# A change to a kernel

A Trainium2 kernel in raw Bass. Each change is traced through the code before it is run; then its result is given, and at the end why.

## The inputs

From the reference program:

~~~python
D_MODEL = 1024
BATCH = 1
SEQ = 1024
DEPTH = 1
GRID_W = 64
D_MIX = D_MODEL
D_CONV = D_MIX // 2
D_ATTN = D_MIX - D_CONV
HEAD_DIM = 64
N_HEADS = D_ATTN // HEAD_DIM
CONV_WIDTH = 31
NA_ROWS = 8
NA_COLS = 16
D_FF = -(-8 * D_MODEL // (3 * 256)) * 256
D_IN = 2 * D_CONV + 3 * D_ATTN
EPS = 1e-6
CHUNK = 64
POOL_WIDTH = D_MODEL // 2
POOL_WINDOWS = (2, 4, 8, 16)
N_POOL_GROUPS = len(POOL_WINDOWS)
POOL_GROUP = POOL_WIDTH // N_POOL_GROUPS
SB_WIDTH = D_MODEL - POOL_WIDTH
SB_HEAD_DIM = 64
SB_HEADS = SB_WIDTH // SB_HEAD_DIM
Q_BLOCK = 128
D_FF_2 = 4 * D_MODEL
PLE_DIM = 256
IN_WIDTH = POOL_WIDTH + 3 * SB_WIDTH
_drawn_inputs = setup_inputs
def setup_inputs(seed=0):
    out = dict(first_inputs(seed))
    for name, value in second_inputs(seed + 1).items():
        if name != "x":
            out[name + "_2"] = value
    return out
def setup_inputs(seed=0):
    import zlib
    import numpy as np
    out = dict(_drawn_inputs(seed))
    spreads = {}
    factors = {'norm1_g': 4.86,
     'q_norm_g': 8.0,
     'k_norm_g': 8.0,
     'rpb': 5.461,
     'dw_bias': 10.656,
     'conv_ln_g': 18.336,
     'conv_ln_b': 17.838,
     'norm2_g': 3.87,
     'pool_scale_2': 21.576,
     'g_ple_2': 19.654,
     'g_mix_pre_2': 8.0,
     'g_sb_2': 8.0,
     'g_mix_post_2': 8.0,
     'g_mlp_pre_2': 8.0,
     'g_mlp_post_2': 8.0}
    for name, (base, spread) in spreads.items():
        noise = np.random.default_rng([zlib.crc32(name.encode()), seed]).standard_normal(out[name].shape)
        drawn = base * np.exp(spread * noise) if base else spread * noise
        out[name] = __import__('jax').numpy.asarray(drawn.astype(out[name].dtype))
    for name, factor in factors.items():
        out[name] = (out[name] * factor).astype(out[name].dtype)
    return out
~~~

## The kernel

This version passes the check below. Parts that the changes do not touch are left out, as marked.

~~~python
import concourse.bass as bass
from concourse import mybir
from contextlib import ExitStack
T = 1024
D = 1024
P = 128
KD = D // P
H2 = T // 2
EPS = 1e-6
GRID_W, ROWS, NA_ROWS, NA_COLS = 64, 16, 8, 16
HEADS, DH = 8, 64
TAPS = 31
PADT = TAPS // 2
FF1, FF2 = 2816, 4096
G = 4
NG1, TAIL = FF1 // P // G, FF1 // P % G
NG2 = FF2 // P // G
MASKED = -1.0e30
WINDOWS = (2, 4, 8, 16)
U_GLU = 0
U_QKV = U_GLU + 8
U_OUT = U_QKV + 12
U_FF = U_OUT + 8
U_TAIL = U_FF + NG1 * 3 * G
U_POOL = U_TAIL + 2 * TAIL + 4
U_QKV2 = U_POOL + 4
U_OUT2 = U_QKV2 + 12
U_MLP = U_OUT2 + 8
U_PLEP = U_MLP + NG2 * 2 * G
U_PLEG = U_PLEP + 4
U_END = U_PLEG + 8
class Chain:
    def __init__(self, eng, sem):
        self.eng, self.sem, self.base, self.local, self.i, self.per = eng, sem, 0, 0, None, 0
    def __call__(self, ins):
        ins.then_inc(self.sem, 1)
        self.local += 1
        return self.local
    def wait(self, mark=None):
        mark = self.local if mark is None else mark
        value = self.base + mark
        self.eng.wait_ge(self.sem, value if self.i is None else self.i * self.per + value)
    def enter(self, i, per):
        self.base, self.local, self.i, self.per = self.base + self.local, 0, i, per
    def leave(self, turns):
        assert self.local == self.per, (self.local, self.per)
        self.base, self.local, self.i = self.base + turns * self.per, 0, None
def key_rows(rp):
    first = [min(max(r - NA_ROWS // 2, 0), ROWS - NA_ROWS) for r in (2 * rp, 2 * rp + 1)]
    return first[0], first[1] + NA_ROWS - first[0]
def sb_tiles():
    out = []
    for h in range(2):
        for half in range(2):
            for b in range(4 * half + 3, -1, -1):
                lo = max(0, b * P - half * H2)
                out.append((h, half, b, lo, H2 - lo))
    return out
GAINS = (("norm1", 8), ("norm2", 8), ("g_mix_pre", 8), ("g_mix_post", 8), ("g_mlp_pre", 8),
         ("g_mlp_post", 8), ("g_ple", 8), ("q_g", 1), ("k_g", 1), ("dw_bias", 4), ("ln_g", 4),
         ("ln_b", 4), ("pool_scale", 4), ("g_sb", 4))
def up32(n):
    return -(-n // 32) * 32
def gains_at():
    at, out = 0, {}
    for name, n in GAINS:
        out[name] = at
        at += n
    return out
def program(nc, x, w_glu, w_qkv, w_out, w_ff, w_ffd, w_tail, w_taild, gains, taps, rpb,
            p_t, w_in2, w_pool, w_out2, w_mlp, w_mlpd, w_plep, w_pleg, out):
    f32, f32r = mybir.dt.float32, mybir.dt.float32r
    ALU, ACT = mybir.AluOpType, mybir.ActivationFunctionType
    ctx = ExitStack()
    with ctx:
        base = 16512
        def at(name, shape, offset, dt=f32):
            return nc.alloc_sbuf_tensor_at(name, shape, dt, offset=base + offset)
        def sem(name):
            return ctx.enter_context(nc.semaphore(name))
        KB32 = 4 * KD * T
        X = at("residual", [P, KD, T], 0)
        INH = at("input_hi", [P, KD, T], KB32, f32r)
        INL = at("input_lo", [P, KD, T], 2 * KB32, f32r)
        QK0 = 3 * KB32
        R2 = 4 * KB32
        W0 = 5 * KB32
        RAW = at("weight_raw", [P, 2, 1024], W0)
        WH = at("weight_hi", [P, 2, 1024], W0 + 8192, f32r)
        WL = at("weight_lo", [P, 2, 1024], W0 + 16384, f32r)
        S0 = W0 + 24576
        RS = at("token_scale", [P, T], S0)
        SQ = at("squares", [P, T], S0 + 4096)
        TA = at("work_a", [P, T], S0 + 8192)
        TB = at("work_b", [P, T], S0 + 12288)
        TC = at("work_c", [P, T], S0 + 16384)
        C0 = S0 + 20480
        IDENT = at("identity", [P, P], C0)
        MEAN = at("mean_all", [P, P], C0 + 512)
        MEANH = at("mean_head", [P, P], C0 + 1024)
        NGAIN = gains.shape[1]
        GN = at("gains_sb", [P, NGAIN], C0 + 1536)
        TP = at("taps_sb", [P, 4, TAPS], C0 + 1536 + up32(4 * NGAIN))
        C1 = C0 + 1536 + up32(4 * NGAIN) + up32(16 * TAPS)
        EPSC = at("eps_col", [P, 2], C1)
        ZERO = at("zero_col", [P, 1], C1 + 64)
        GS = at("qk_gain", [P, 2], C1 + 32)
        UP = at("glu_padded", [P, 4, T + 2 * PADT], 0)
        UW = 4 * (T + 2 * PADT)
        U4 = up32(4 * UW)
        BT = [at(f"bias_table{i}", [P, 16, GRID_W], U4 + 4096 * i) for i in range(2)]
        BI = at("bias_inner", [P, 9, GRID_W], U4 + 8192)
        SB = [at(f"scores{i}", [P, 9 * GRID_W], U4 + 8192 + 2304 * (i + 1)) for i in range(2)]
        ST = at("softmax_stats", [P, 3, 16], U4 + 8192 + 3 * 2304)
        OC = [at(f"attn_out{c}", [P, T], up32(c * UW)) for c in range(4)]
        QH, QL, KH, KL = (at(n, [P, T], QK0 + 4096 * i, f32r)
                          for i, n in enumerate(("q_hi", "q_lo", "k_hi", "k_lo")))
        V = at("v_tokens", [P, 8, P], QK0 + 16384)
        PT = [at(f"probs_t{i}", [P, 5, P], QK0 + 20480 + 2560 * i) for i in range(2)]
        Y = at("conv_out", [P, 4, T], R2)
        NEG = at("masked_tile", [P, T], R2 + 16384)
        HH = at("hidden_hi", [P, G, T], R2, f32r)
        HL = at("hidden_lo", [P, G, T], R2 + 16384, f32r)
        UB = at("pool_u", [P, 4, T], R2)
        OB = [at(f"sb_out{c}", [P, T], QK0 + 16384 + 4096 * c) for c in range(4)]
        V2 = at("v2_tokens", [P, 8, P], R2 + 16384)
        NTRI = at("minus_tri", [P, P], R2 + 20480)
        NONE = at("minus_ones", [P, P], R2 + 20992)
        NMASK = at("diag_masked", [P, P], R2 + 21504)
        KEEP = at("diag_keep", [P, P], R2 + 22016)
        WP = at("w_pool_sb", [P, 4, P], R2 + 22528)
        EX = [at(f"sb_e{i}", [P, H2], R2 + 24576 + 2048 * i) for i in range(2)]
        SP_ = [at(f"sb_softplus{i}", [P, H2], R2 + 28672 + 2048 * i) for i in range(2)]
        RUN = at("sb_running", [P, H2], S0 + 4096)
        AW = at("sb_weights", [P, H2], S0 + 6144)
        MM = at("branch_out", [P, KD, T], QK0)
        PPH = at("ple_in_hi", [P, 2, T], R2, f32r)
        PPL = at("ple_in_lo", [P, 2, T], R2 + 8192, f32r)
        GL = at("gate_lo", [P, KD, T], QK0, f32r)
        EMB = at("embedding", [P, KD, T], KB32)
        PPF = at("ple_in", [P, 2, T], R2 + 16384)
        PS = ctx.enter_context(nc.psum_tensor("ps", [P, 8, H2], f32))
        def bank(b, n=2):
            return PS[:, b:b + n, :].rearrange("p b t -> p (b t)")
        names = """w_loaded0 w_loaded1 w_hi w_split unit_done bank_free consts_ready gains_in x_in0 x_in1 x_in2 x_in3
            split_hi split_lo sq_ready sq_added mean_done ln_exp scale_ready
            glu_sig qk_sq norm_sum qk_y0 qk_scaled qk_hi qk_lo v_tr v_ready
            neg_ready neg_out table_out bt_in0 bt_in1 bi_ready scores_done scores_max probs_done probs_scaled
            pt_done pt_sb pv_done head_done conv_out_done attn_out_done
            ln_in ln_mean ln_cent ln_sq ln_ssq ln_var ln_y0 ln_norm ln_silu mix_hi mix_lo
            aux_free ff_silu ff_h ff_hi ff_lo ff_acc
            act_chain dve_chain pool_chain
            sb_const sb_z sb_abs sb_lse sb_sp sb_cum sb_exp sb_pv sb_o sb_osq sb_osum
            sb_o0 sb_on pool_d pool_y pool_done q2_hi q2_lo v2_tr v2_ready pool_w_in
            post_sq post_y0 post_rs post_x
            ple_p_in ple_hi ple_lo ple_sig ple_out stored""".split()
        s = {n: sem(n) for n in names}
        block = ctx.enter_context(nc.Block())
        pool_, act_, dve_ = nc.gpsimd, nc.scalar, nc.vector
        g_of = gains_at()
        def g(name, k=0):
            return GN[:, g_of[name] + k:g_of[name] + k + 1]
        BD = nc.dram_tensor("bias_tables", [HEADS, P, 16 * GRID_W], f32).ap()
        N_TABLE_DMAS = 2 * (HEADS + NA_COLS - 1)
        @block.sync
        def _(sp):
            def load_unit(u, slot, src, width=1024):
                if not isinstance(u, int) or u >= 2:
                    sp.wait_ge(s["w_split"], u - 1)
                sp.dma_start(RAW[:, slot, 0:width], src).then_inc(s[f"w_loaded{slot}"], 16)
            def load_units(u0, w, n, width=1024):
                with sp.Fori(0, n // 2) as i:
                    for slot in range(2):
                        load_unit(i * 2 + u0 + slot, slot, w[bass.ds(i * 2 + slot, 1), :, :]
                                  .rearrange("u p n -> (u p) n"), width)
# ... lines 176 to 236 left out
        def _(pool):
# ... lines 238 to 252 left out
            pool_.memset(EPSC[:, 1:2], EPS).then_inc(s["consts_ready"], 1)
            def split(u, slot, turn, width=1024):
                pool.wait_ge(s[f"w_loaded{slot}"], turn)
                if not isinstance(u, int) or u >= 2:
                    pool.wait_ge(s["unit_done"], u - 1)
                raw = RAW[:, slot, 0:width]
                pool_.tensor_tensor(WH[:, slot, 0:width], raw, ZERO[:].to_broadcast([P, width]), ALU.add).then_inc(s["w_hi"], 1)
                pool.wait_ge(s["w_hi"], u + 1)
                pool_.tensor_tensor(WL[:, slot, 0:width], raw, WH[:, slot, 0:width].bitcast(f32),
                                    ALU.subtract).then_inc(s["w_split"], 1)
            def splits(u0, n, width=1024):
                with pool.Fori(0, n // 2) as i:
                    for slot in range(2):
                        split(i * 2 + (u0 + slot), slot, i * 16 + 8 * u0 + 16, width)
# ... lines 267 to 288 left out
        def _(pe):
# ... lines 290 to 305 left out
            def mean(mat, src, b, signal):
                for h in range(2):
                    last = mm(PS[:, b + h, :], mat[:], src[:, h * H2:(h + 1) * H2], start=True, stop=True)
                last.then_inc(s[signal], 1)
            def inputs(hi0, lo0):
                def ready(k):
                    pe.wait_ge(s["split_hi"], hi0 + k + 1)
                    pe.wait_ge(s["split_lo"], lo0 + k + 1)
                return ready
# ... lines 315 to 324 left out
            for c in range(4):
# ... lines 326 to 344 left out
                for b in range(8):
                    last = nc.tensor.transpose(PS[:, 4 + b // 4, (b % 4) * P:(b % 4 + 1) * P],
                                               TC[:, b * P:(b + 1) * P], IDENT[:])
                last.then_inc(s["v_tr"], 1)
                pe.wait_ge(s["bank_free"], u + 3)
                def scores(n):
                    h, rp = n // 8, n % 8
                    ks, nk = key_rows(rp)
                    lo = DH * h
                    if n == 0:
                        pe.wait_ge(s["qk_hi"], 2 * c + 2)
                        pe.wait_ge(s["qk_lo"], 2 * c + 2)
                    else:
                        pe.wait_ge(s["scores_max"], 16 * c + n)
                    for q, k_, step in ((QH, KH, 0), (QH, KL, 1), (QL, KH, 2)):
                        for b, w in ((0, 512), (1, nk * GRID_W - 512)):
                            if w:
                                last = mm(PS[:, 2 + b, 0:w], q[lo:lo + DH, rp * P:(rp + 1) * P],
                                          k_[lo:lo + DH, ks * GRID_W + b * 512:ks * GRID_W + b * 512 + w],
                                          start=(step == 0), stop=(step == 2))
                    last.then_inc(s["scores_done"], 1)
                def turn(n):
                    _, nk = key_rows(n % 8)
                    pe.wait_ge(s["probs_scaled"], 16 * c + n + 1)
                    if n:
                        pe.wait_ge(s["pt_sb"], 16 * c + n)
                    else:
                        pe.wait_ge(s["v_ready"], c + 1)
                    for b in range(5 if nk == 9 else 4):
                        w = P if b < 4 else GRID_W
                        last = nc.tensor.transpose(PS[0:w, 4 + b // 4, (b % 4) * P:(b % 4 + 1) * P],
                                                   SB[n % 2][:, b * P:b * P + w], IDENT[:])
                    last.then_inc(s["pt_done"], 1)
                def values(n):
                    h, rp = n // 8, n % 8
                    ks, nk = key_rows(rp)
                    pe.wait_ge(s["pt_sb"], 16 * c + n + 1)
                    if n == 0 and c:
                        pe.wait_ge(s["attn_out_done"], c)
                    nb = 5 if nk == 9 else 4
                    for b in range(nb):
                        w = P if b < 4 else GRID_W
                        last = mm(PS[DH * h:DH * (h + 1), 6 + rp // 4, (rp % 4) * P:(rp % 4 + 1) * P],
                                  V[0:w, ks // 2 + b, DH * h:DH * (h + 1)], PT[n % 2][0:w, b, :],
                                  start=(b == 0), stop=(b == nb - 1), skip_group_check=True)
                    last.then_inc(s["pv_done"], 1)
                scores(0)
                for n in range(16):
                    if n < 15:
                        scores(n + 1)
                    turn(n)
                    if n:
                        values(n - 1)
                values(15)
            pe.wait_ge(s["ln_in"], 1)
            mean(MEAN, TA, 0, "ln_mean")
            pe.wait_ge(s["ln_ssq"], 4)
            mean(MEAN, TA, 2, "ln_var")
            pe.wait_ge(s["aux_free"], 1)
            for j in range(8):
                u = U_OUT + j
                if j >= 4:
                    pe.wait_ge(s["bank_free"], u - 3)
                elif j == 3:
                    pe.wait_ge(s["attn_out_done"], 4)
                def mix_ready(k):
                    pe.wait_ge(s["mix_hi"], k + 1)
                    pe.wait_ge(s["mix_lo"], k + 1)
                unit(u, j % 2, 2 * (j % 4), k_ready=mix_ready if j == 0 else None)
            def scale_sum(squares):
                pe.wait_ge(s["sq_added"], squares)
                mean(MEAN, SQ, 6, "mean_done")
            def scale_left(n):
                pe.wait_ge(s["scale_ready"], n)
            pe.wait_ge(s["bank_free"], U_FF)
            scale_sum(2 * KD)
            def ff_group(i, u0, n_h, up, split0, first=False, ready=None, scale=0):
                for j in range(up * n_h):
                    u = i * (up * G + G) + (u0 + j)
# ... lines 424 to 426 left out
                    else:
                        pe.wait_ge(s["bank_free"], u - 3)
                    if first and j == 3:
                        scale_left(scale)
                    unit(u, j % 2, 2 * (j % 4), k_ready=ready if (first and j == 0) else None)
                for m in range(4):
                    u = i * (up * G + G) + (u0 + up * n_h + m)
                    if up * n_h >= 4 and m < 2:
                        pe.wait_ge(s["bank_free"], u - m - (2 if m == 0 else 0))
                    else:
                        pe.wait_ge(s["bank_free"], u - 1)
                    def hidden(k):
                        pe.wait_ge(s["ff_hi"], i * n_h + (split0 + k + 1))
                        pe.wait_ge(s["ff_lo"], i * n_h + (split0 + k + 1))
# ... lines 441 to 453 left out
            for j in range(4):
# ... lines 455 to 458 left out
                for h in range(2):
                    last = mm(PS[:, 6 + h, :], WP[:, j, :], UB[:, j, h * H2:(h + 1) * H2], start=True, stop=True)
                last.then_inc(s["pool_y"], 1)
            pe.wait_ge(s["pool_done"], 4)
            pe.wait_ge(s["sb_const"], 1)
            tile = 0
            for c in range(4):
                u = U_QKV2 + 3 * c
                pe.wait_ge(s["bank_free"], u - 1)
                if c:
                    pe.wait_ge(s["sb_exp"], tile)
                for j in range(3):
                    pe.wait_ge(s["bank_free"], u + j - 1)
# ... lines 472 to 475 left out
                for b in range(8):
                    last = nc.tensor.transpose(PS[:, 4 + b // 4, (b % 4) * P:(b % 4 + 1) * P],
                                               TC[:, b * P:(b + 1) * P], IDENT[:])
                last.then_inc(s["v2_tr"], 1)
                pe.wait_ge(s["q2_hi"], 2 * c + 2)
                pe.wait_ge(s["q2_lo"], 2 * c + 2)
                pe.wait_ge(s["bank_free"], u + 3)
                tiles = sb_tiles()
                def z_tile(n):
                    h, half, b, lo, w = tiles[n]
                    r = DH * h
                    if n >= 4:
                        pe.wait_ge(s["sb_exp"], c * len(tiles) + n - 3)
                    for q, k_, step in ((QH, KH, 0), (QL, KH, 1), (QH, KL, 2)):
                        last = mm(PS[:, n % 4, lo:], k_[r:r + DH, b * P:(b + 1) * P],
                                  q[r:r + DH, half * H2 + lo:(half + 1) * H2],
                                  start=(step == 0), stop=(step == 2), skip_group_check=True)
                    last.then_inc(s["sb_z"], 1)
                def cum_tile(n):
                    h, half, b, lo, w = tiles[n]
                    diag = b * P >= half * H2
                    pe.wait_ge(s["sb_sp"], c * len(tiles) + n + 1)
                    if diag:
                        mm(PS[:, n % 4, lo:lo + P], IDENT[:], NMASK[:], start=False, stop=False,
                           skip_group_check=True)
                    if b < 4 * half + 3:
                        mm(PS[:, n % 4, lo:], NONE[:], RUN[:, lo:], start=False, stop=False,
                           skip_group_check=True)
                    mm(PS[:, n % 4, lo:], NTRI[:], SP_[n % 2][:, lo:], start=False, stop=True,
                       skip_group_check=True).then_inc(s["sb_cum"], 1)
                def pv_tile(n):
                    h, half, b, lo, w = tiles[n]
                    pe.wait_ge(s["sb_exp"], c * len(tiles) + n + 1)
                    if n == 0:
                        pe.wait_ge(s["v2_ready"], c + 1)
                        if c:
                            pe.wait_ge(s["sb_on"], c)
                    mm(PS[DH * h:DH * (h + 1), 6 + half, lo:], V2[:, b, DH * h:DH * (h + 1)],
                       AW[:, lo:], start=(b == 4 * half + 3), stop=(b == 0),
                       skip_group_check=True).then_inc(s["sb_pv"], 1)
                z_tile(0)
                z_tile(1)
                for n in range(len(tiles)):
                    if n + 2 < len(tiles):
                        z_tile(n + 2)
                    cum_tile(n)
                    if n:
                        pv_tile(n - 1)
                pv_tile(len(tiles) - 1)
                tile += len(tiles)
                pe.wait_ge(s["sb_osq"], c + 1)
                mean(MEANH, TA, 4, "sb_osum")
            for j in range(8):
                u = U_OUT2 + j
                if j >= 4:
                    pe.wait_ge(s["bank_free"], u - 3)
                elif j == 0:
                    pe.wait_ge(s["sb_exp"], tile)
                elif j == 2:
                    pe.wait_ge(s["sb_on"], 4)
                def mix_ready(k):
                    pe.wait_ge(s["mix_hi"], 8 + k + 1)
                    pe.wait_ge(s["mix_lo"], 8 + k + 1)
# ... lines 539 to 549 left out
                def p_ready(k):
                    pe.wait_ge(s["ple_hi"], k + 1)
                    pe.wait_ge(s["ple_lo"], k + 1)
# ... lines 553 to 566 left out
        def _(act):
            chain = Chain(act, s["act_chain"])
            copy = lambda out, in_, scale=1.0: act_.activation(out, in_, ACT.Copy, scale=scale)
            lnexp = "natural_log_exp_and_others"
            sq_count = [0]
            def square(src, dst):
                n = sq_count[0]
                if n >= 2:
                    act.wait_ge(s["sq_added"], n - 1)
                act_.activation(dst, src, ACT.Square).then_inc(s["sq_ready"], 1)
                sq_count[0] += 1
            def first_guess(ps, dst, wait, value, signal, scale=1.0):
                act.wait_ge(s[wait], value)
                act_.preload_act_table_set(lnexp)
                chain(act_.activation(dst, ps, ACT.Ln, bias=EPSC[:, 0:1], scale=scale))
                chain.wait()
                act_.activation(dst, dst, ACT.Exp, scale=-0.5).then_inc(s[signal], 1)
            def hi(k, src, gain):
                act_.activation(INH[:, k, :], src, ACT.Identity, scale=gain).then_inc(s["split_hi"], 1)
            act.wait_ge(s["gains_in"], 32)
            act.wait_ge(s["consts_ready"], 1)
# ... lines 588 to 615 left out
            for c in range(4):
                act.wait_ge(s["bank_free"], 2 * c + 1)
                act_.activation(TB[:], TA[:], ACT.Sigmoid).then_inc(s["glu_sig"], 1)
                if c == 1:
                    bias_windows()
            for c in range(4):
                for j, t in ((0, TA), (1, TB)):
                    act.wait_ge(s["bank_free"], U_QKV + 3 * c + j + 1)
                    if c or j:
                        act.wait_ge(s["qk_scaled"], 2 * c + j)
                    act_.activation(SQ[:], t[:], ACT.Square).then_inc(s["qk_sq"], 1)
                    first_guess(bank(4), SQ[:], "norm_sum", 2 * c + j + 1, "qk_y0")
                    act.wait_ge(s["qk_scaled"], 2 * c + j + 1)
# ... lines 629 to 638 left out
                    def exps(m):
                        wm = key_rows(m % 8)[1] * GRID_W
                        act.wait_ge(s["scores_max"], 16 * c + m + 1)
                        act_.activation(SB[m % 2][:, 0:wm], SB[m % 2][:, 0:wm], ACT.Exp, scale=-1.0,
                                        bias=ST[:, 0, m:m + 1], accum_out=ST[:, 1, m:m + 1])\
                            .then_inc(s["probs_done"], 1)
# ... lines 645 to 658 left out
            for c in range(4):
                act.wait_ge(s["ln_cent"], c + 1)
                if c >= 2:
                    act.wait_ge(s["ln_ssq"], c - 1)
                act_.activation((TB, TC)[c % 2][:], Y[:, c, :], ACT.Square).then_inc(s["ln_sq"], 1)
            first_guess(bank(2), RS[:], "ln_var", 1, "ln_y0", scale=2.0)
            def mix_hi(k, src):
                copy(INH[:, k, :], src).then_inc(s["mix_hi"], 1)
# ... lines 667 to 676 left out
            def squares_of(u0, signal="bank_free"):
                for k in range(KD):
                    act.wait_ge(s[signal], u0 + k + 1)
                    square(X[:, k, :], (TA, TB)[k % 2][:])
            def next_input(name, u_done, wait=None):
                act.wait_ge(s["unit_done"], u_done)
                for k in range(KD):
                    if wait:
                        wait(k)
                    hi(k, X[:, k, :], g(name, k))
# ... lines 687 to 689 left out
            def ff_hi(i, u0, n_h, up, h0):
                for n in range(n_h):
                    act.wait_ge(s["bank_free"], i * (up * G + G) + (u0 + up * n + 1))
                    if up == 2:
                        act_.activation(TB[:], TA[:], ACT.Silu).then_inc(s["ff_silu"], 1)
                    else:
                        act_.activation(TB[:], TA[:], ACT.Square).then_inc(s["ff_silu"], 1)
                    if up == 2:
                        act.wait_ge(s["ff_h"], i * n_h + (h0 + n + 1))
# ... lines 699 to 707 left out
            def two_chunks(u0, name):
                for m in range(4):
                    act.wait_ge(s["bank_free"], u0 + m + 1)
                    for k in (2 * m, 2 * m + 1):
                        square(X[:, k, :], (TA, TB)[k % 2][:])
                        hi(k, X[:, k, :], g(name, k))
            two_chunks(U_TAIL + 2 * TAIL, "g_mix_pre")
            first_guess(bank(6), RS[:], "mean_done", 3, "ln_exp")
            act_.preload_act_table_set(lnexp)
            tiles = sb_tiles()
            for c in range(4):
                for j in range(2):
                    act.wait_ge(s["bank_free"], U_QKV2 + 3 * c + j + 1)
                    if c:
                        act.wait_ge(s["sb_z"], c * len(tiles))
                    copy((QH, KH)[j][:], (TA, TB)[j][:]).then_inc(s["q2_hi"], 1)
                act.wait_ge(s["v2_tr"], c + 1)
                if c:
                    act.wait_ge(s["sb_pv"], c * len(tiles))
                copy(V2[:, :, :].rearrange("p b d -> p (b d)"), bank(4)).then_inc(s["v2_ready"], 1)
                def lse(n):
                    h, half, b, lo, w = tiles[n]
                    act.wait_ge(s["sb_z"], c * len(tiles) + n + 1)
                    if n >= 2:
                        act.wait_ge(s["sb_sp"], c * len(tiles) + n - 1)
                    e = EX[n % 2][:, lo:]
                    chain(act_.activation(e, PS[:, n % 4, lo:], ACT.Abs))
                    chain.wait()
                    chain(act_.activation(e, e, ACT.Exp, scale=-1.0))
                    chain.wait()
                    act_.activation(e, e, ACT.Ln, bias=1.0).then_inc(s["sb_lse"], 1)
                lse(0)
                for n in range(len(tiles)):
                    h, half, b, lo, w = tiles[n]
                    if n + 1 < len(tiles):
                        lse(n + 1)
                    act.wait_ge(s["sb_cum"], c * len(tiles) + n + 1)
                    if n:
                        act.wait_ge(s["sb_pv"], c * len(tiles) + n)
                    act_.activation(AW[:, lo:], PS[:, n % 4, lo:], ACT.Exp).then_inc(s["sb_exp"], 1)
                act.wait_ge(s["sb_pv"], (c + 1) * len(tiles))
                chain(copy(OB[c][:], bank(6)))
                chain.wait()
                act_.activation(TA[:], OB[c][:], ACT.Square).then_inc(s["sb_osq"], 1)
                first_guess(bank(4), TB[:], "sb_osum", c + 1, "sb_o0")
            for c in range(4):
                if c == 0:
                    act.wait_ge(s["unit_done"], U_OUT2)
                    act.wait_ge(s["pool_done"], 4)
                mix_hi(c, UB[:, c, :])
            for c in range(4):
                act.wait_ge(s["sb_on"], c + 1)
                mix_hi(4 + c, OB[c][:])
            for k in range(KD):
                act.wait_ge(s["bank_free"], U_OUT2 + k + 1)
                square(MM[:, k, :], (TA, TB)[k % 2][:])
            first_guess(bank(6), RS[:], "mean_done", 4, "ln_exp")
            def after_residual(x0, name):
                for k in range(KD):
                    act.wait_ge(s["post_x"], x0 + k + 1)
                    square(X[:, k, :], (TA, TB)[k % 2][:])
                    hi(k, X[:, k, :], g(name, k))
# ... lines 770 to 786 left out
            for k in range(KD):
                act.wait_ge(s["bank_free"], U_PLEG + k + 1)
                act_.activation((TA, TB)[k % 2][:], (TA, TB)[k % 2][:], ACT.Sigmoid).then_inc(s["ple_sig"], 1)
        @block.vector
        def _(dve):
            chain = Chain(dve, s["dve_chain"])
            stt, tt, ts = dve_.scalar_tensor_tensor, dve_.tensor_tensor, dve_.tensor_scalar
            added = [0]
            def add_square():
                n = added[0]
                dve.wait_ge(s["sq_ready"], n + 1)
                if n % KD:
                    dve.wait_ge(s["sq_added"], n)
                t = (TA, TB)[n % 2]
                if n % KD == 0:
                    dve_.tensor_copy(SQ[:], t[:]).then_inc(s["sq_added"], 1)
                else:
                    tt(SQ[:], SQ[:], t[:], ALU.add).then_inc(s["sq_added"], 1)
                added[0] += 1
            def refine(ps, y0, scale=1.0):
                chain(stt(ps, ps, EPS / scale, y0, ALU.add, ALU.mult))
                chain.wait()
                chain(stt(ps, ps, -0.5 * scale, y0, ALU.mult, ALU.mult))
                chain.wait()
                return stt(y0, ps, 1.5, y0, ALU.add, ALU.mult)
            def lo(k, src, gain=1.0):
                stt(INL[:, k, :], src, gain, INH[:, k, :].bitcast(f32), ALU.mult, ALU.subtract)\
                    .then_inc(s["split_lo"], 1)
            def scale_from(n):
                dve.wait_ge(s["ln_exp"], n)
                refine(bank(6), RS[:]).then_inc(s["scale_ready"], 1)
                dve.wait_ge(s["scale_ready"], n)
# ... lines 819 to 825 left out
            for c in range(4):
                dve.wait_ge(s["unit_done"], 2 * c + 1)
                if c:
                    dve.wait_ge(s["glu_sig"], c)
                tt(TA[:], bank(4 * (c % 2)), RS[:], ALU.mult).then_inc(s["bank_free"], 1)
                dve.wait_ge(s["bank_free"], 2 * c + 1)
                dve.wait_ge(s["unit_done"], 2 * c + 2)
                tt(TC[:], bank(4 * (c % 2) + 2), RS[:], ALU.mult).then_inc(s["bank_free"], 1)
                dve.wait_ge(s["bank_free"], 2 * c + 2)
                dve.wait_ge(s["glu_sig"], c + 1)
# ... lines 836 to 839 left out
            def conv(c, first, last):
                for t in range(first, last):
                    src = UP[:, c, t:t + T]
                    if t == 0:
                        ins = ts(Y[:, c, :], src, TP[:, c, 0:1], g("dw_bias", c), ALU.mult, ALU.add)
                    else:
                        ins = stt(Y[:, c, :], src, TP[:, c, t:t + 1], Y[:, c, :], ALU.mult, ALU.add)
                    if t == TAPS - 1:
                        ins.then_inc(s["conv_out_done"], 1)
                        dve.wait_ge(s["conv_out_done"], c + 1)
                    else:
                        chain(ins)
                        chain.wait()
            for c in range(4):
                u = U_QKV + 3 * c
                def evac(j, t):
                    dve.wait_ge(s["unit_done"], u + j + 1)
                    tt(t[:], bank(2 * ((u + j) % 2)), RS[:], ALU.mult).then_inc(s["bank_free"], 1)
                    dve.wait_ge(s["bank_free"], u + j + 1)
                def normed(j, t):
                    dve.wait_ge(s["qk_y0"], 2 * c + j + 1)
                    chain(refine(bank(4), SQ[:]))
                    chain.wait()
                    stt(t[:], t[:], GS[:, j:j + 1], SQ[:], ALU.mult, ALU.mult).then_inc(s["qk_scaled"], 1)
                    dve.wait_ge(s["qk_scaled"], 2 * c + j + 1)
                    dve.wait_ge(s["qk_hi"], 2 * c + j + 1)
                    hi_ = (QH, KH)[j][:].bitcast(f32)
                    tt((QL, KL)[j][:], t[:], hi_, ALU.subtract).then_inc(s["qk_lo"], 1)
                def probs(m):
                    w = key_rows(m % 8)[1] * GRID_W
                    dve.wait_ge(s["probs_done"], 16 * c + m + 1)
                    chain(dve_.reciprocal(ST[:, 2, m:m + 1], ST[:, 1, m:m + 1]))
                    chain.wait()
                    ts(SB[m % 2][:, 0:w], SB[m % 2][:, 0:w], ST[:, 2, m:m + 1], None, ALU.mult)\
                        .then_inc(s["probs_scaled"], 1)
# ... lines 875 to 882 left out
                normed(1, TB)
                for n in range(16):
                    h, rp = 2 * c + n // 8, n % 8
                    ks, nk = key_rows(rp)
                    w = nk * GRID_W
                    if rp == 0:
                        dve.wait_ge(s[f"bt_in{h % 2}"], 16 * (h // 2 + 1))
                        chain(dve_.tensor_copy(BI[:], BT[h % 2][:, 3:12, :]))
                        chain.wait()
                        chain(dve_.memset(BI[0:GRID_W, 8, :], MASKED))
                        chain(dve_.memset(BI[GRID_W:P, 0, :], MASKED))
                        chain.wait()
                    first = ks - 2 * rp + NA_ROWS - 1
                    bias = BI[:] if nk == 9 else BT[h % 2][:, first:first + nk, :]
                    dve.wait_ge(s["scores_done"], 16 * c + n + 1)
                    if n >= 2:
                        dve.wait_ge(s["pt_done"], 16 * c + n - 1)
                    dve_.tensor_tensor_reduce(
                        out=SB[n % 2][:, 0:w], in0=bank(2)[:, 0:w], in1=bias.rearrange("p r c -> p (r c)"),
                        scale=-1.0, scalar=3.0e38, op0=ALU.add, op1=ALU.min,
                        accum_out=ST[:, 0, n:n + 1]).then_inc(s["scores_max"], 1)
                    if n:
                        probs(n - 1)
                    conv(c, 11 + n, 12 + n)
                probs(15)
                conv(c, 27, TAPS)
            chain(tt(TA[:], Y[:, 0, :], Y[:, 1, :], ALU.add))
            chain.wait()
            chain(tt(TA[:], TA[:], Y[:, 2, :], ALU.add))
            chain.wait()
            tt(TA[:], TA[:], Y[:, 3, :], ALU.add).then_inc(s["ln_in"], 1)
            dve.wait_ge(s["ln_mean"], 1)
            for c in range(4):
                stt(Y[:, c, :], bank(0), -2.0, Y[:, c, :], ALU.mult, ALU.add).then_inc(s["ln_cent"], 1)
            for c in range(4):
                dve.wait_ge(s["ln_sq"], c + 1)
                t = (TB, TC)[c % 2]
                if c == 0:
                    dve_.tensor_copy(TA[:], t[:]).then_inc(s["ln_ssq"], 1)
                else:
                    dve.wait_ge(s["ln_ssq"], c)
                    tt(TA[:], TA[:], t[:], ALU.add).then_inc(s["ln_ssq"], 1)
            dve.wait_ge(s["ln_y0"], 1)
            refine(bank(2), RS[:], scale=2.0).then_inc(s["aux_free"], 1)
            dve.wait_ge(s["aux_free"], 1)
            for c in range(4):
                tt(Y[:, c, :], Y[:, c, :], RS[:], ALU.mult).then_inc(s["ln_norm"], 1)
            def mix_lo(k, src, n0):
                dve.wait_ge(s["mix_hi"], n0 + k + 1)
                tt(INL[:, k, :], src, INH[:, k, :].bitcast(f32), ALU.subtract).then_inc(s["mix_lo"], 1)
            for k in range(KD):
                mix_lo(k, Y[:, k, :] if k < 4 else OC[k - 4][:], 0)
            for k in range(KD):
                dve.wait_ge(s["unit_done"], U_OUT + k + 1)
                dve.wait_ge(s[f"x_in{k // 2}"], 32)
                tt(X[:, k, :], bank(2 * (k % 4)), X[:, k, :], ALU.add).then_inc(s["bank_free"], 1)
                if k:
                    add_square()
            add_square()
            for k in range(KD):
                dve.wait_ge(s["split_hi"], KD + k + 1)
                lo(k, X[:, k, :], g("norm2", k))
            scale_from(2)
            def ff_lo(i, u0, n_h, up, h0, target, ff_first=False, after=None):
                per = up * G + G
                for n in range(n_h):
                    b = 4 * (n % 2) if up == 2 else 2 * (n % 4)
                    dve.wait_ge(s["unit_done"], i * per + (u0 + up * n + 1))
                    if not (ff_first and n == 0):
                        dve.wait_ge(s["ff_silu"], i * n_h + (h0 + n))
                        dve.wait_ge(s["ff_lo"], i * n_h + (h0 + n))
                    if up == 2:
                        tt(TA[:], bank(b), RS[:], ALU.mult).then_inc(s["bank_free"], 1)
                        dve.wait_ge(s["bank_free"], i * per + (u0 + up * n + 1))
                        dve.wait_ge(s["unit_done"], i * per + (u0 + up * n + 2))
                        tt(TC[:], bank(b + 2), RS[:], ALU.mult).then_inc(s["bank_free"], 1)
                        dve.wait_ge(s["bank_free"], i * per + (u0 + up * n + 2))
                        dve.wait_ge(s["ff_silu"], i * n_h + (h0 + n + 1))
                        tt(TC[:], TC[:], TB[:], ALU.mult).then_inc(s["ff_h"], 1)
                        dve.wait_ge(s["ff_h"], i * n_h + (h0 + n + 1))
                        src = TC
# ... lines 964 to 968 left out
                    dve.wait_ge(s["ff_hi"], i * n_h + (h0 + n + 1))
                    tt(HL[:, n, :], src[:], HH[:, n, :].bitcast(f32), ALU.subtract).then_inc(s["ff_lo"], 1)
                for m in range(4):
                    dve.wait_ge(s["unit_done"], i * per + (u0 + up * n_h + m + 1))
                    for c in range(2):
# ... lines 974 to 977 left out
                        else:
                            ins = tt(dst, src, dst, ALU.add)
                        if c == 0:
                            ins.then_inc(s["ff_acc"], 1)
                        else:
                            ins.then_inc(s["bank_free"], 1)
            def tail_lo():
                for m in range(4):
                    for k in (2 * m, 2 * m + 1):
                        add_square()
                        dve.wait_ge(s["split_hi"], 2 * KD + k + 1)
                        lo(k, X[:, k, :], g("g_mix_pre", k))
            ff_lo(0, U_FF, G, 2, 0, X, ff_first=True)
            with dve.Fori(1, NG1) as i:
# ... lines 992 to 999 left out
            for j in range(4):
                dve.wait_ge(s["unit_done"], U_POOL + j + 1)
                tt(UB[:, j, :], bank(2 * (j % 4)), RS[:], ALU.mult).then_inc(s["bank_free"], 1)
                dve.wait_ge(s["bank_free"], U_POOL + j + 1)
            for j, w in enumerate(WINDOWS):
                src, bufs, step = UB[:, j, :], [TA[:], TB[:]], 1
                while step < w:
                    dst = bufs[0]
                    chain(dve_.tensor_copy(dst[:, 0:step], src[:, 0:step]))
                    chain(tt(dst[:, step:], src[:, step:], src[:, 0:T - step], ALU.add))
                    chain.wait()
                    src, bufs, step = dst, bufs[::-1], 2 * step
# ... lines 1012 to 1016 left out
            for j in range(4):
                dve.wait_ge(s["pool_y"], j + 1)
                ts(UB[:, j, :], bank(6), g("pool_scale", j), None, ALU.mult).then_inc(s["pool_done"], 1)
            tiles = sb_tiles()
            for c in range(4):
                u = U_QKV2 + 3 * c
                def evac2(j, t):
                    dve.wait_ge(s["unit_done"], u + j + 1)
                    stt(t[:], bank(2 * ((u + j) % 2)), DH ** -0.5 if j == 0 else 1.0, RS[:],
                        ALU.mult, ALU.mult).then_inc(s["bank_free"], 1)
                    dve.wait_ge(s["bank_free"], u + j + 1)
                for j in range(2):
                    evac2(j, (TA, TB)[j])
                    dve.wait_ge(s["q2_hi"], 2 * c + j + 1)
                    tt((QL, KL)[j][:], (TA, TB)[j][:], (QH, KH)[j][:].bitcast(f32), ALU.subtract)\
                        .then_inc(s["q2_lo"], 1)
                evac2(2, TC)
                dve.wait_ge(s["q2_lo"], 2 * c + 2)
                for n in range(len(tiles)):
                    h, half, b, l0, w = tiles[n]
                    N = c * len(tiles) + n
                    sp_ = SP_[n % 2]
                    dve.wait_ge(s["sb_lse"], N + 1)
                    if n >= 2:
                        dve.wait_ge(s["sb_cum"], N - 1)
                    if b < 4 * half + 3:
                        dve.wait_ge(s["sb_cum"], N)
                        top, pl = tiles[n - 1][2] == 4 * half + 3, tiles[n - 1][3]
                        before = SP_[(n - 1) % 2][:, pl:]
                        if top:
                            chain(dve_.memset(RUN[:, 0:pl], 0.0))
                            chain(dve_.tensor_copy(RUN[:, pl:], before))
                        else:
                            chain(tt(RUN[:, pl:], RUN[:, pl:], before, ALU.add))
                        chain.wait()
                    softplus = stt(sp_[:, l0:], PS[:, n % 4, l0:], 0.0, EX[n % 2][:, l0:], ALU.max, ALU.add)
                    if b * P >= half * H2:
                        chain(softplus)
                        chain.wait()
                        softplus = tt(sp_[:, l0:l0 + P], sp_[:, l0:l0 + P], KEEP[:], ALU.mult)
                    softplus.then_inc(s["sb_sp"], 1)
                    dve.wait_ge(s["sb_sp"], N + 1)
                dve.wait_ge(s["sb_o0"], c + 1)
                chain(refine(bank(4), TB[:]))
                chain.wait()
                stt(OB[c][:], OB[c][:], g("g_sb", c), TB[:], ALU.mult, ALU.mult).then_inc(s["sb_on"], 1)
                dve.wait_ge(s["sb_on"], c + 1)
            for k in range(KD):
                mix_lo(k, UB[:, k, :] if k < 4 else OB[k - 4][:], 8)
            dve.wait_ge(s["mix_lo"], 16)
            for k in range(KD):
                dve.wait_ge(s["unit_done"], U_OUT2 + k + 1)
                dve_.tensor_copy(MM[:, k, :], bank(2 * (k % 4))).then_inc(s["bank_free"], 1)
                if k:
                    add_square()
            add_square()
            def residual(name):
                for k in range(KD):
                    chain(stt(MM[:, k, :], MM[:, k, :], g(name, k), RS[:], ALU.mult, ALU.mult))
                    chain.wait()
                    tt(X[:, k, :], X[:, k, :], MM[:, k, :], ALU.add).then_inc(s["post_x"], 1)
            scale_from(4)
            residual("g_mix_post")
            for k in range(KD):
                add_square()
                dve.wait_ge(s["split_hi"], 3 * KD + k + 1)
                lo(k, X[:, k, :], g("g_mlp_pre", k))
            scale_from(5)
            h0 = NG1 * G + TAIL
# ... lines 1086 to 1090 left out
            for k in range(2):
                dve.wait_ge(s["ple_hi"], k + 1)
                tt(PPL[:, k, :], PPF[:, k, :], PPH[:, k, :].bitcast(f32), ALU.subtract).then_inc(s["ple_lo"], 1)
            for m in range(4):
                dve.wait_ge(s["unit_done"], U_PLEP + m + 1)
                chain(dve_.tensor_copy(EMB[:, 2 * m, :], bank(4 * (m % 2))))
                dve_.tensor_copy(EMB[:, 2 * m + 1, :], bank(4 * (m % 2) + 2)).then_inc(s["bank_free"], 1)
                for k in range(2):
                    add_square()
            scale_from(6)
            residual("g_mlp_post")
            for k in range(KD):
                dve.wait_ge(s["split_hi"], 4 * KD + k + 1)
                tt(GL[:, k, :], X[:, k, :], INL[:, k, :].bitcast(f32), ALU.subtract).then_inc(s["split_lo"], 1)
            for k in range(KD):
                add_square()
            scale_from(7)
            for k in range(KD):
# ... lines 1109 to 1112 left out
                if k == 0:
                    dve.wait_ge(s["sq_added"], 7 * KD)
                dve_.tensor_copy(t[:], bank(2 * (k % 4))).then_inc(s["bank_free"], 1)
                dve.wait_ge(s["bank_free"], U_PLEG + k + 1)
                chain(stt(EMB[:, k, :], EMB[:, k, :], g("g_ple", k), RS[:], ALU.mult, ALU.mult))
# ... lines 1118 to 1120 left out
                chain.wait()
                tt(X[:, k, :], X[:, k, :], t[:], ALU.add).then_inc(s["ple_out"], 1)
def units(w, k_chunks, cols):
    k, n = w.shape
    w = w.reshape(k // (P * k_chunks), k_chunks, P, n // cols, cols)
    return w.transpose(0, 3, 2, 1, 4).reshape(-1, P, k_chunks * cols)
def columns(*vectors):
    import numpy as np
    return np.concatenate([v.reshape(-1, P).T for v in vectors], axis=1)
def kernel(x, norm1_g, w_in, q_norm_g, k_norm_g, rpb, dw_kernel, dw_bias, conv_ln_g, conv_ln_b, w_out,
# ... lines 1131 to 1136 left out
    def interleave(*ws):
        return np.stack(ws, axis=1).reshape(-1, *ws[0].shape[1:])
    def chunks(a):
        return a.T.reshape(-1, P, T).transpose(1, 0, 2)
# ... lines 1141 to 1170 left out
    for name, a in arrays.items():
        arrays[name] = a = np.ascontiguousarray(a)
        aps[name] = nc.dram_tensor(name, a.shape, mybir.dt.from_np(a.dtype), kind="ExternalInput").ap()
    aps["out"] = nc.dram_tensor("out", (P, KD, T), mybir.dt.float32, kind="ExternalOutput").ap()
# ... lines 1175 to 1179 left out
~~~

## The check

Each version is built for the chip and then run in the instruction-level simulator with its race detector on. The run must end, and the outputs must be finite and agree with the reference within bounds. A version can fail by a data race, a semaphore race, a deadlock, NaN or inf, wrong values, a read of memory that it has not written, or a refusal by the build. The simulator fills memory that was never written with NaN and refuses most reads of bytes that still belong to an earlier tile. The race detector takes semaphore waits and drains, with what follows from them, as order. Queue order serves between TensorE's matmuls and transposes, except in the row-tile case below; on another engine it does not order a compute instruction's write after an earlier compute instruction's read, whatever the distance. It also counts as data races, when nothing orders them, two engines on one PSUM bank and 32-partition quadrant, reads included; two matmuls from different row tiles of one tiling mode into one bank and quadrant; and two Pool instructions in which different Q7 cores both read or both write the same 16 partitions, the cores being counted from each operand's start partition. A wait on an engine's compute instruction covers its earlier compute instructions. Most reads of SBUF or PSUM bytes last written under another tensor's name are refused, padding included.

## Change 1, to the kernel above

~~~diff
--- before.py
+++ after.py
@@ -131,8 +131,8 @@
         WP = at("w_pool_sb", [P, 4, P], R2 + 22528)
         EX = [at(f"sb_e{i}", [P, H2], R2 + 24576 + 2048 * i) for i in range(2)]
         SP_ = [at(f"sb_softplus{i}", [P, H2], R2 + 28672 + 2048 * i) for i in range(2)]
-        RUN = at("sb_running", [P, H2], S0 + 4096)
-        AW = at("sb_weights", [P, H2], S0 + 6144)
+        RUN = [at(f"sb_running{i}", [P, H2], o) for i, o in enumerate((S0 + 4096, R2 + 22528))]
+        AW = [at("sb_weights0", [P, H2], S0 + 6144), TA[:, 0:H2]]
         MM = at("branch_out", [P, KD, T], QK0)
         PPH = at("ple_in_hi", [P, 2, T], R2, f32r)
         PPL = at("ple_in_lo", [P, 2, T], R2 + 8192, f32r)
@@ -392,9 +392,9 @@
                 for n in range(16):
                     if n < 15:
                         scores(n + 1)
-                    turn(n)
                     if n:
                         values(n - 1)
+                    turn(n)
                 values(15)
             pe.wait_ge(s["ln_in"], 1)
             mean(MEAN, TA, 0, "ln_mean")
@@ -499,7 +499,7 @@
                         mm(PS[:, n % 4, lo:lo + P], IDENT[:], NMASK[:], start=False, stop=False,
                            skip_group_check=True)
                     if b < 4 * half + 3:
-                        mm(PS[:, n % 4, lo:], NONE[:], RUN[:, lo:], start=False, stop=False,
+                        mm(PS[:, n % 4, lo:], NONE[:], RUN[n % 2][:, lo:], start=False, stop=False,
                            skip_group_check=True)
                     mm(PS[:, n % 4, lo:], NTRI[:], SP_[n % 2][:, lo:], start=False, stop=True,
                        skip_group_check=True).then_inc(s["sb_cum"], 1)
@@ -511,7 +511,7 @@
                         if c:
                             pe.wait_ge(s["sb_on"], c)
                     mm(PS[DH * h:DH * (h + 1), 6 + half, lo:], V2[:, b, DH * h:DH * (h + 1)],
-                       AW[:, lo:], start=(b == 4 * half + 3), stop=(b == 0),
+                       AW[n % 2][:, lo:], start=(b == 4 * half + 3), stop=(b == 0),
                        skip_group_check=True).then_inc(s["sb_pv"], 1)
                 z_tile(0)
                 z_tile(1)
@@ -742,9 +742,9 @@
                     if n + 1 < len(tiles):
                         lse(n + 1)
                     act.wait_ge(s["sb_cum"], c * len(tiles) + n + 1)
-                    if n:
-                        act.wait_ge(s["sb_pv"], c * len(tiles) + n)
-                    act_.activation(AW[:, lo:], PS[:, n % 4, lo:], ACT.Exp).then_inc(s["sb_exp"], 1)
+                    if n >= 2:
+                        act.wait_ge(s["sb_pv"], c * len(tiles) + n - 1)
+                    act_.activation(AW[n % 2][:, lo:], PS[:, n % 4, lo:], ACT.Exp).then_inc(s["sb_exp"], 1)
                 act.wait_ge(s["sb_pv"], (c + 1) * len(tiles))
                 chain(copy(OB[c][:], bank(6)))
                 chain.wait()
@@ -901,10 +901,8 @@
                         out=SB[n % 2][:, 0:w], in0=bank(2)[:, 0:w], in1=bias.rearrange("p r c -> p (r c)"),
                         scale=-1.0, scalar=3.0e38, op0=ALU.add, op1=ALU.min,
                         accum_out=ST[:, 0, n:n + 1]).then_inc(s["scores_max"], 1)
-                    if n:
-                        probs(n - 1)
                     conv(c, 11 + n, 12 + n)
-                probs(15)
+                    probs(n)
                 conv(c, 27, TAPS)
             chain(tt(TA[:], Y[:, 0, :], Y[:, 1, :], ALU.add))
             chain.wait()
@@ -1040,14 +1038,15 @@
                     if n >= 2:
                         dve.wait_ge(s["sb_cum"], N - 1)
                     if b < 4 * half + 3:
-                        dve.wait_ge(s["sb_cum"], N)
                         top, pl = tiles[n - 1][2] == 4 * half + 3, tiles[n - 1][3]
                         before = SP_[(n - 1) % 2][:, pl:]
+                        run, run0 = RUN[n % 2], RUN[(n - 1) % 2]
+                        if pl > l0:
+                            chain(dve_.memset(run[:, l0:pl], 0.0))
                         if top:
-                            chain(dve_.memset(RUN[:, 0:pl], 0.0))
-                            chain(dve_.tensor_copy(RUN[:, pl:], before))
+                            chain(dve_.tensor_copy(run[:, pl:], before))
                         else:
-                            chain(tt(RUN[:, pl:], RUN[:, pl:], before, ALU.add))
+                            chain(tt(run[:, pl:], run0[:, pl:], before, ALU.add))
                         chain.wait()
                     softplus = stt(sp_[:, l0:], PS[:, n % 4, l0:], 0.0, EX[n % 2][:, l0:], ALU.max, ALU.add)
                     if b * P >= half * H2:
~~~

### Trace

1. Hunks, in order.
 - Declarations: `RUN` becomes two [P, 512] f32 buffers, `sb_running0` at S0+4096 and `sb_running1` at R2+22528. `AW` becomes `sb_weights0` at S0+6144 plus the view `TA[:, 0:H2]`.
 - PE attention loop: `values(n - 1)` moves ahead of `turn(n)`; banks 4-5, 6-7, semaphores `pt_sb`, `probs_scaled`, `attn_out_done`.
 - `cum_tile`: reads `RUN[n % 2]`.
 - `pv_tile`: reads `AW[n % 2]`.
 - ACT tile loop: writes `AW[n % 2]`, and the `sb_pv` wait goes from count n to n-1, for n >= 2.
 - DVE attention: `probs(n)` after this trip's conv tap replaces `probs(n - 1)` before it.
 - DVE tile loop: `sb_cum` wait for N removed; memset of `[l0:pl]`; sum taken from `run0` into `run`.

2. Addresses. `sb_running1` is 512*4 = 2048 bytes, R2+22528 to R2+24576. That is exactly `WP` ([P, 4, P] = 2048 bytes). `KEEP` ends at R2+22528 and `EX[0]` starts at R2+24576, so neither is touched. `sb_running0` ends where `sb_weights0` begins. `TA` is allocated above the new `AW` line, and slicing such a view again is the form already used by `bank(2)[:, 0:w]`. Operands stay f32 in SBUF at partition 0. No space is added.

3. Can `sb_running1` overwrite `WP` while it is wanted? The readers of `WP` printed are the `pool_y` matmuls. DVE runs `dve.wait_ge(s["pool_y"], j + 1)` up to 4 before any tile, and first writes `RUN[1]` at c=0, n=1. All four products are complete by then, and no printed line reads `WP` afterwards.

4. Are all bytes of `RUN` read under the right name? Tiles per head are b=3..0 with lo 384, 256, 128, 0, then b=7..0 with lo 384, 256, 128, 0, 0, 0, 0, 0; 24 tiles in all.
 - n=0 is top: no write and no read of `RUN`.
 - n=1: l0=256, pl=384. Memset `RUN[1][256:384]`, copy SP_[0] into `[384:]`; PE reads `[256:]`.
 - n=2: l0=128, pl=256. Memset `RUN[0][128:256]`; `[256:]` = `RUN[1][256:]` + SP_[1]. PE reads `[128:]`.
 - n=3: l0=0, pl=128, `RUN[1]` fully written.
 - n=4 top. n=5: `RUN[1][256:]` rewritten from SP_[0], so the sum of the earlier half is dropped as needed.
 - n=8: l0=pl=0, no memset, the sum covers all columns.
 - n=23: b=0, `RUN[1]` from `RUN[0]`; complete.
 Every range read was written by that tile, and `run0[:, pl:]` is just what tile n-1 wrote. The total is the same running sum as before.

5. Does the removed `sb_cum` N wait leave `RUN` unguarded? Tile n writes `RUN[n % 2]`, last read by PE in cum n-2. `dve.wait_ge(s["sb_cum"], N - 1)` for n >= 2 counts cum n-2. At n=5, `RUN[1]` was read by cum 3, and count 4 is awaited. For n=1 at c >= 1 the prior reader is cum 23 of the former c; DVE passed `sb_o0` c, which follows ACT's waits on all of that c's `sb_pv`. DVE's own read of `RUN[n % 2]` at tile n-1 is closed by that tile's `chain.wait()`. The memset and the copy or sum write disjoint columns, and `chain.wait()` after both precedes `sb_sp`, which PE awaits before reading.

6. Did that wait also hold PSUM apart? DVE at tile n reads bank n%4. PE may now be running cum n-1 in bank (n-1)%4, and z tiles n+1 or n+2 go to other banks. PE's next write to bank n%4 is cum n, behind `sb_sp` N+1. ACT's Abs read of bank n%4 finished before `sb_lse` N+1, and ACT's Exp read follows `sb_cum` N+1. The Trainium skill's PSUM page makes the unit bank and quadrant, reads included; these four banks never coincide without a wait. `SP_[n % 2]`, read by cum n-2, is covered by the same N-1 count; its DVE read as `before` at tile n-1 is covered by the chain.

7. `AW`. Exp of tile n writes `AW[n % 2]`, read by pv n-2; the wait is for `sb_pv` count n-1, which includes index n-2. At n=2 count 1 is pv 0. At n=0 and 1 for c >= 1, ACT already waited for `(c + 1) * len(tiles)` in the former c. PE issues cum n, then pv n-1, which waits for exp n-1; exp n needs only cum n and pv n-2, both earlier in PE's queue. z tile n+2 needs exp n-2. No cycle appears.

8. Is `TA` free when tile 1 writes it? DVE's `evac2(0, TA)` writes it, ACT copies it to `QH` with `q2_hi`, DVE subtracts it into `QL` with `q2_lo`. PE waits `q2_lo` 2c+2 before z, and ACT waits `sb_cum` before its Exp. Both reads are therefore complete. TC and TB are separate tensors.
 At the end ACT waits for all 24 `sb_pv`, then Square overwrites all of `TA`; `mean(MEANH, TA, ...)` reads it after `sb_osq`. DVE's next `evac2(0, TA)` comes after `sb_o0`, which follows `sb_osum`, the completion of that mean. The name written and read is `TA` throughout. `AW[0]` keeps lo: columns written just before pv reads them.

9. PE attention order. Trip 0: scores(1), turn(0). Trip 1: scores(2), values(0), turn(1). Trip 15: values(14), turn(15), then values(15). `values(n-1)` waits `pt_sb` 16c+n, the very count `turn(n)` already required, so no later event is demanded. V is covered because `turn(0)` waits `v_ready`. Banks 6-7 against 4-5 do not meet. `PT[n % 2]`, refilled after turn(n), was read by values(n-2), now even earlier in the queue relative to that turn. `values(0)` adds `attn_out_done` c ahead of turn(1); that increment is in omitted lines, and nothing printed makes it depend on turn(1) of the next c.

10. DVE attention order. Trip n: wait `scores_done` n+1, for n >= 2 wait `pt_done` n-1, reduce into SB[n%2], conv tap 11+n, then probs(n) waiting `probs_done` n+1. ACT's `exps(n)` needs only `scores_max` n+1, just posted.
 Does it deadlock with PE? turn(n) needs `probs_scaled` n+1, now from trip n. scores(n+1) needs `scores_max` n+1, also trip n. DVE trip n+1 needs scores(n+1) and turn(n-1), both before turn(n). At n=0: scores(0), max 1, scores(1), probs(0), turn(0), with trip 1 free to run. At n=15 no scores follow; probs(15) then turn(15). The remaining ACT copy lines are left out; a copy of PT n needs turn(n), which the new order enables earlier.

11. Data in that move. SB[n%2] is rewritten at trip n+2 only after turn(n) (`pt_done`). For the next c, `scores_done` of trip 0 is a PE completion later than turn(14) and turn(15). `BI` rewritten at n=8 follows chain waits of conv and probs(7), which cover the earlier reduces. ST[:,2,m] is chained before its use. Conv taps 11..26 then 27..30 are unchanged in order and count. The chains here lie outside device loops, so altered counts follow `local` and upset no `per`.

12. Weighing. No data, order or naming fault was found. The riskiest new access is the ACT write into `TA[:, 0:H2]` at tile 1, closed by `q2_lo` → z → `sb_cum` before it and `sb_pv` after it; next is `RUN[1]` over `WP`, closed by the `pool_y` wait. The forecast is that this version passes, with the omitted ACT lines of attention as the remaining doubt.

Verdict before the run: it passes the check (chance of passing: 88 in 100).

### Result

The version passed the check.

## Why change 1 passed

A near version read memory that it had not written, or went out of bounds:

~~~text
RuntimeError: Attempt to read data for sbuf tensor sb_running1_106 (id: 63) accessed memory that's potentially conflicting with
  - w_pool_sb_100 (line 78, 
~~~

From that version to this one:

~~~diff
--- before.py
+++ after.py
@@ -1042,8 +1042,6 @@
                         before = SP_[(n - 1) % 2][:, pl:]
                         run, run0 = RUN[n % 2], RUN[(n - 1) % 2]
-                        if top and pl:
+                        if pl > l0:
                             chain(dve_.memset(run[:, l0:pl], 0.0))
-                        elif pl > l0:
-                            chain(dve_.tensor_copy(run[:, l0:pl], run0[:, l0:pl]))
                         if top:
                             chain(dve_.tensor_copy(run[:, pl:], before))
~~~

The riskiest point is placing one of the two alternating running sums, `sb_running1`, on bytes that `WP` owned. Because `RUN[n % 2]` is built from `RUN[(n - 1) % 2]`, a tile may take from the other buffer only columns which the previous tile wrote. The line that ensures this is `if pl > l0:` with `chain(dve_.memset(run[:, l0:pl], 0.0))`; the sum then reads only `run0[:, pl:]`.

The near version, outside the `top and pl` case and where `pl > l0`, ran `dve_.tensor_copy(run[:, l0:pl], run0[:, l0:pl])`. At n=2, l0=128 and pl=256, so it read `RUN[1][:, 128:256]`. Tile n=1 had written only columns 256 to 511: a memset of 256:384 and a copy into 384:. Columns 128:256 still belonged to `w_pool_sb`, which occupies the same 2048 bytes. The message names `sb_running1` and `w_pool_sb`; the part printed does not name the instruction, but by the code the n=2 copy at c=0 is the only read of `sb_running1` columns not yet written under that name, and it is a line the repair removes.

The single-buffer kernel was protected by `chain(dve_.memset(RUN[:, 0:pl], 0.0))`, which cleared every lower column at the first non-top tile.

The deciding rule, from the check and the message, is that most reads of bytes last written under another tensor's name are refused.

The trace in hindsight. The forecast was right. Step 4 decided it: it walked n=1, n=2 and n=3 with l0 and pl and showed that `run0[:, pl:]` is exactly what the previous tile wrote; the near version failed by also reading `run0[:, l0:pl]`, below that range. Step 2 had found the overlap with `WP`, and step 3 closed the overwrite through `pool_y`.



Step 9 rested partly on the left-out lines that raise `attn_out_done`, and step 10 on the left-out ACT copy of `PT`. The pass settles both doubts for the simulator, along with the dropped `sb_cum` wait and the use of `TA` as a second `AW`; a chip run is not run.

To carry over. When one accumulating buffer becomes an alternating pair over reused memory, check for each tile that the columns taken from the other buffer were written by the previous tile under that name. Columns that become live at a tile need a fresh zero, because the old single-buffer clear no longer covers them.
